# Block order in the first feed-forward tile after a gMLP pass, and the schedule that prefetches the feed-forward weights at the end of that pass

A Trainium2 kernel in raw Bass for eight cores, reviewed for correctness before it was run.

## The reference

~~~python
import jax, jax.numpy as jnp
from jax import lax
import numpy as np
D_MODEL = 1024
BATCH = 4
SEQ = 8192
DEPTH = 4
N_MIXERS = 2
EPS = 1e-6
CHUNK = 128
A_WIDTH = 2 * D_MODEL
A_GROUPS = 8
A_GROUP_DIM = A_WIDTH // A_GROUPS
B_WINDOWS = (2, 4, 8, 16)
B_GROUPS = len(B_WINDOWS)
B_WIDTH = D_MODEL
B_GROUP_DIM = B_WIDTH // B_GROUPS
D_FF = ((8 * D_MODEL + 3 * 256 - 1) // (3 * 256)) * 256
N_A_LAYERS = (DEPTH + 1) // 2
N_B_LAYERS = DEPTH // 2
kernel_name = 'hybrid_gmlp_pool_swiglu_trunk'
def rmsnorm(x, g):
    xf = x.astype(jnp.float32)
    y = xf * lax.rsqrt(jnp.mean(xf * xf, axis=-1, keepdims=True) + EPS)
    return (y * g.astype(jnp.float32)).astype(x.dtype)
def layernorm(x, g, b):
    xf = x.astype(jnp.float32)
    mu = jnp.mean(xf, axis=-1, keepdims=True)
    xc = xf - mu
    var = jnp.mean(xc * xc, axis=-1, keepdims=True)
    y = xc * lax.rsqrt(var + EPS) * g.astype(jnp.float32) + b.astype(jnp.float32)
    return y.astype(x.dtype)
def mixer_a(h, w_in, ln_g, ln_b, w_s, b_s, w_out):
    bsz, s, _ = h.shape
    z = jax.nn.gelu(h @ w_in, approximate=False)
    u, v = jnp.split(z, 2, axis=-1)
    v = layernorm(v, ln_g, ln_b)
    n_chunks = s // CHUNK
    v = v.reshape(bsz, n_chunks, CHUNK, A_GROUPS, A_GROUP_DIM)
    u = u.reshape(bsz, n_chunks, CHUNK, A_GROUPS, A_GROUP_DIM)
    causal = jnp.tril(jnp.ones((CHUNK, CHUNK), dtype=bool))
    w = jnp.where(causal[None], w_s, jnp.zeros_like(w_s))
    sv = jnp.einsum('gts,bnsgd->bntgd', w, v)
    sv = sv + jnp.transpose(b_s)[None, None, :, :, None]
    gated = (u * sv).reshape(bsz, s, A_WIDTH)
    return gated @ w_out
def mixer_b(h, w_in, w_grp, scale, w_out):
    bsz, s, _ = h.shape
    p = h @ w_in
    pf = p.astype(jnp.float32)
    cs = jnp.cumsum(pf, axis=1)
    cs0 = jnp.concatenate([jnp.zeros((bsz, 1, B_WIDTH), jnp.float32), cs], axis=1)
    t = jnp.arange(s)
    pooled = []
    for g, win in enumerate(B_WINDOWS):
        lo, hi = g * B_GROUP_DIM, (g + 1) * B_GROUP_DIM
        c = cs0[..., lo:hi]
        c_pad = jnp.concatenate([jnp.zeros((bsz, win - 1, B_GROUP_DIM), jnp.float32), c], axis=1)
        total = c[:, 1:] - c_pad[:, :s]
        count = jnp.minimum(t + 1, win).astype(jnp.float32)
        pooled.append(total / count[None, :, None] - pf[..., lo:hi])
    pooled = jnp.stack(pooled, axis=2)
    mixed = jnp.einsum('bsgd,gde->bsge', pooled, w_grp.astype(jnp.float32))
    mixed = mixed.reshape(bsz, s, B_WIDTH) * scale.astype(jnp.float32)
    return mixed.astype(h.dtype) @ w_out
def swiglu(h, w_gate, w_up, w_down):
    return (jax.nn.silu(h @ w_gate) * (h @ w_up)) @ w_down
def setup_inputs(seed: int = 0) -> dict:
    key = jax.random.key(seed)
    ks = jax.random.split(key, 20)
    f32 = jnp.float32
    d = D_MODEL
    x = jax.random.normal(ks[0], (BATCH, SEQ, d), f32)
    a_w_in = jax.random.normal(ks[1], (N_A_LAYERS, d, 2 * A_WIDTH), f32) * d ** -0.5
    a_ln_g = 1.0 + 0.02 * jax.random.normal(ks[2], (N_A_LAYERS, A_WIDTH), f32)
    a_ln_b = 0.02 * jax.random.normal(ks[3], (N_A_LAYERS, A_WIDTH), f32)
    a_w_s = jnp.tril(jax.random.normal(ks[4], (N_A_LAYERS, A_GROUPS, CHUNK, CHUNK), f32) * CHUNK ** -0.5)
    a_b_s = 1.0 + 0.1 * jax.random.normal(ks[5], (N_A_LAYERS, A_GROUPS, CHUNK), f32)
    a_w_out = jax.random.normal(ks[6], (N_A_LAYERS, A_WIDTH, d), f32) * A_WIDTH ** -0.5
    b_w_in = jax.random.normal(ks[7], (N_B_LAYERS, d, B_WIDTH), f32) * d ** -0.5
    b_w_grp = jax.random.normal(ks[8], (N_B_LAYERS, B_GROUPS, B_GROUP_DIM, B_GROUP_DIM), f32) * B_GROUP_DIM ** -0.5
    b_scale = 1.0 + 0.1 * jax.random.normal(ks[9], (N_B_LAYERS, B_WIDTH), f32)
    b_w_out = jax.random.normal(ks[10], (N_B_LAYERS, B_WIDTH, d), f32) * B_WIDTH ** -0.5
    mix_pre_g = 1.0 + 0.02 * jax.random.normal(ks[11], (DEPTH, d), f32)
    mix_post_g = 1.0 + 0.02 * jax.random.normal(ks[12], (DEPTH, d), f32)
    ffn_pre_g = 1.0 + 0.02 * jax.random.normal(ks[13], (DEPTH, d), f32)
    ffn_post_g = 1.0 + 0.02 * jax.random.normal(ks[14], (DEPTH, d), f32)
    ffn_w_gate = jax.random.normal(ks[15], (DEPTH, d, D_FF), f32) * d ** -0.5
    ffn_w_up = jax.random.normal(ks[16], (DEPTH, d, D_FF), f32) * d ** -0.5
    ffn_w_down = jax.random.normal(ks[17], (DEPTH, D_FF, d), f32) * D_FF ** -0.5
    return {'x': x, 'a_w_in': a_w_in, 'a_ln_g': a_ln_g, 'a_ln_b': a_ln_b,
            'a_w_s': a_w_s, 'a_b_s': a_b_s, 'a_w_out': a_w_out,
            'b_w_in': b_w_in, 'b_w_grp': b_w_grp, 'b_scale': b_scale, 'b_w_out': b_w_out,
            'mix_pre_g': mix_pre_g, 'mix_post_g': mix_post_g,
            'ffn_pre_g': ffn_pre_g, 'ffn_post_g': ffn_post_g,
            'ffn_w_gate': ffn_w_gate, 'ffn_w_up': ffn_w_up, 'ffn_w_down': ffn_w_down}
def reference(x, a_w_in, a_ln_g, a_ln_b, a_w_s, a_b_s, a_w_out,
              b_w_in, b_w_grp, b_scale, b_w_out,
              mix_pre_g, mix_post_g, ffn_pre_g, ffn_post_g,
              ffn_w_gate, ffn_w_up, ffn_w_down):
    for i in range(DEPTH):
        j = i // N_MIXERS
        h = rmsnorm(x, mix_pre_g[i])
        if i % N_MIXERS == 0:
            m = mixer_a(h, a_w_in[j], a_ln_g[j], a_ln_b[j], a_w_s[j], a_b_s[j], a_w_out[j])
        else:
            m = mixer_b(h, b_w_in[j], b_w_grp[j], b_scale[j], b_w_out[j])
        x = x + rmsnorm(m, mix_post_g[i])
        h = rmsnorm(x, ffn_pre_g[i])
        f = swiglu(h, ffn_w_gate[i], ffn_w_up[i], ffn_w_down[i])
        x = x + rmsnorm(f, ffn_post_g[i])
    return x
~~~

## The kernel before

This version read memory that it had not written, or went out of bounds:

~~~text
RuntimeError: Attempt to read data for sbuf tensor U_60 (id: 23) accessed memory that's potentially conflicting with
  - G_56 (line 196, 
~~~

~~~python
import numpy as np
import concourse.bass as bass
import concourse.mybir as mybir
from concourse.bass_utils import run_bass_kernel_spmd
F32 = mybir.dt.float32
BF16 = mybir.dt.bfloat16
I32 = mybir.dt.int32
AF = mybir.ActivationFunctionType
ALU = mybir.AluOpType
AX = mybir.AxisListType
NCORES = 8
D = 1024
KC = 8
T = 512
NCHUNK = 33
SKIP = 31
DFF = 2816
NJ = DFF // 128
NJP = NJ // 2
EPS = 1e-6
MAGIC = float(0x5F3759DF)
GC_LNG, GC_LNB, GC_BSC, GC_N = 0, 32, 64, 80
BASE = 16512
PIECE = 8192
W_BYTES = 135168
DN_OFF = NJP * PIECE
class Op:
    __slots__ = ("eng", "fn", "deps", "sig", "sigidx", "dsem", "dval", "pos", "gidx", "clk", "ckey")
    def __init__(self, eng, fn, dsem=None, dval=0):
        self.eng = eng
        self.fn = fn
        self.deps = []
        self.sig = False
        self.sigidx = 0
        self.dsem = dsem
        self.dval = dval
class Sched:
    ENGS = ("pe", "act", "dve", "pool", "sp")
    def __init__(self):
        self.ops = {e: [] for e in self.ENGS}
        self.res = {}
        self.dma_count = {}
        self.eclk = {e: {} for e in self.ENGS}
        self.gcount = 0
    def add(self, eng, fn, reads=(), writes=(), dsem=None, after=()):
        if dsem is not None:
            self.dma_count[dsem] = self.dma_count.get(dsem, 0) + 16
            op = Op(eng, fn, dsem, self.dma_count[dsem])
            op.ckey = ("dma", id(dsem))
            op.pos = op.dval
        else:
            op = Op(eng, fn)
            op.ckey = eng
            op.pos = len(self.ops[eng]) + 1
        self.gcount += 1
        op.gidx = self.gcount
        deps = {id(d): d for d in after}
        res = self.res
        for k in reads:
            rec = res.get(k)
            if rec is not None and rec[0] is not None:
                deps[id(rec[0])] = rec[0]
        for k in writes:
            rec = res.get(k)
            if rec is not None:
                if rec[0] is not None:
                    deps[id(rec[0])] = rec[0]
                for r in rec[1].values():
                    deps[id(r)] = r
        cand = []
        for d in deps.values():
            if d is op:
                continue
            if d.dsem is None and op.dsem is None and d.eng == eng and eng == "pe":
                continue
            cand.append(d)
        ek = self.eclk[eng]
        cand.sort(key=lambda d: -d.gidx)
        for d in cand:
            if ek.get(d.ckey, 0) >= d.pos:
                continue
            op.deps.append(d)
            for k, v in d.clk.items():
                if ek.get(k, 0) < v:
                    ek[k] = v
        clk = dict(ek)
        clk[op.ckey] = op.pos
        op.clk = clk
        rkey = op.ckey if op.dsem is None else (op.ckey, op.pos)
        for k in reads:
            rec = res.get(k)
            if rec is None:
                res[k] = [None, {rkey: op}]
            else:
                rec[1][rkey] = op
        for k in writes:
            res[k] = [op, {}]
        self.ops[eng].append(op)
        return op
    def emit(self, nc, engsem):
        for e in self.ENGS:
            for op in self.ops[e]:
                for d in op.deps:
                    if d.dsem is None:
                        d.sig = True
        for e in self.ENGS:
            n = 0
            for op in self.ops[e]:
                if op.dsem is None and op.sig:
                    n += 1
                    op.sigidx = n
        ops = self.ops
        def run(eng_name, eng):
            seen = {}
            for op in ops[eng_name]:
                need = {}
                for d in op.deps:
                    if d.dsem is not None:
                        sem, val = d.dsem, d.dval
                    else:
                        sem, val = engsem[d.eng], d.sigidx
                    k = id(sem)
                    if k not in need or need[k][1] < val:
                        need[k] = (sem, val)
                for k, (sem, val) in need.items():
                    if seen.get(k, 0) < val:
                        eng.wait_ge(sem, val)
                        seen[k] = val
                inst = op.fn(eng)
                if op.dsem is not None:
                    inst.then_inc(op.dsem, 16)
                elif op.sig:
                    inst.then_inc(engsem[eng_name], 1)
        with nc.Block() as block:
            @block.tensor
            def _(e):
                run("pe", e)
            @block.scalar
            def _(e):
                run("act", e)
            @block.vector
            def _(e):
                run("dve", e)
            @block.gpsimd
            def _(e):
                run("pool", e)
            @block.sync
            def _(e):
                run("sp", e)
                for sem, cnt in self.dma_count.items():
                    e.wait_ge(sem, cnt)
def split_chunks(n):
    sizes = {0: [4] * (n // 4), 1: [4] * (n // 4 - 2) + [3] * 3, 2: [4] * (n // 4 - 1) + [3] * 2,
             3: [4] * (n // 4) + [3]}[n % 4]
    out = []
    c = 0
    for s in sizes:
        out.append(list(range(c, c + s)))
        c += s
    return out
class Tile_:
    def __init__(self, pidx, kind, layer, i, chunks, last):
        self.pidx, self.kind, self.layer, self.i = pidx, kind, layer, i
        self.chunks, self.last = chunks, last
        self.n = len(chunks) * 128
def build_nc():
    nc = bass.Bass("TRN2", target_bir_lowering=False)
    S = Sched()
    def dram(name, shape, dt=F32, kind="ExternalInput"):
        return nc.dram_tensor(name, list(shape), dt, kind=kind).ap()
    x_in = dram("x_in", [NCHUNK, 128, D])
    y_out = dram("y_out", [NCHUNK, 128, D], kind="ExternalOutput")
    xs = nc.dram_tensor("xs", [NCHUNK, 128, D], F32).ap()
    hs = nc.dram_tensor("hs", [NCHUNK, 128, D], BF16).ap()
    w_gu = dram("w_gu", [4, NJP, 128, 4096])
    w_dn = dram("w_dn", [4, 128, NJ * D])
    w_av = dram("w_av", [2, 4, 128, 4096])
    w_au = dram("w_au", [2, 4, 128, 4096])
    w_ao = dram("w_ao", [2, 128, 16 * D])
    w_bi = dram("w_bi", [2, 128, KC * D])
    w_bo = dram("w_bo", [2, 128, KC * D])
    w_bg = dram("w_bg", [2, 128, 4 * 2 * 256])
    gains = dram("gains", [16, D])
    gvec_d = dram("gvec", [128, GC_N])
    wsT_d = dram("a_w_sT", [2, 128, 1024])
    bs_d = dram("a_b_s", [2, 1024])
    maskT_d = dram("maskT", [128, 128])
    ident_d = dram("ident", [128, 128])
    pm_d = dram("poolm", [128, 3 * 512])
    KG = 256
    class Buf:
        def __init__(self, name, off, cols, dt):
            self.esz = 2 if dt == BF16 else 4
            self.off = off
            self.cols = cols
            self.t = nc.alloc_sbuf_tensor_at(name, [128, cols], dt, offset=BASE + off)
        def v(self, c0=0, n=None):
            if n is None:
                n = self.cols - c0
            return self.t[:, c0:c0 + n]
        def k(self, c0=0, n=None):
            if n is None:
                n = self.cols - c0
            lo = self.off + c0 * self.esz
            hi = lo + n * self.esz
            return tuple(range(lo // KG, (hi + KG - 1) // KG))
    o = W_BYTES
    NXR, NHB, NST = 4, 2, 8
    XR = [Buf("XR%d" % i, o + i * 4096, 1024, F32) for i in range(NXR)]
    o += NXR * 4096
    HB = [Buf("HB%d" % i, o + i * 2048, 1024, BF16) for i in range(NHB)]
    o += NHB * 2048
    TMP = Buf("TMP", o, 1024, F32)
    MSA = [Buf("MSA%d" % i, o + i * 2048, 512, F32) for i in range(2)]
    o += 4096
    GPRE = Buf("GPRE", o, 1024, F32)
    o += 4096
    GPOST = Buf("GPOST", o, 1024, F32)
    o += 4096
    H = [Buf("H%d" % i, o + i * 8192, 4096, BF16) for i in range(2)]
    o += 16384
    GREG = o
    G = Buf("G", GREG, NJ * T, BF16)
    SG = Buf("SG", GREG + 24576, 512, F32)
    XP = [Buf("XP%d" % i, GREG + i * 4096, 1024, F32) for i in range(2)]
    U = Buf("U", GREG + 8192, 16 * T, BF16)
    MSA.append(Buf("MSA2", GREG + 24576, 512, F32))
    NP = 3
    PL = [Buf("PL%d" % i, GREG + 12288 + i * 2048, 1024, BF16) for i in range(NP)]
    P = [Buf("P%d" % i, GREG + 12288 + (NP + i) * 2048, 1024, BF16) for i in range(NP)]
    HBX = HB + [Buf("HB%d" % i, GREG + 10240 - 2048 * (i - 2), 1024, BF16) for i in range(2, 5)]
    o += 26624
    ONE = Buf("ONE", o, 128, BF16)
    o += 256
    IDN = Buf("IDN", o, 128, BF16)
    o += 256
    GV = Buf("GV", o, GC_N, F32)
    o += 512
    LN = Buf("LN", o, 64, F32)
    o += 256
    ST = [Buf("ST%d" % i, o + i * 64, 16, F32) for i in range(NST)]
    o += NST * 64
    assert BASE + o <= 229344, o
    GU = [Buf("GU%d" % i, i * PIECE, 4096, BF16) for i in range(NJP)]
    DN = Buf("DN", DN_OFF, NJ * D, BF16)
    WV = [Buf("WV%d" % i, 16384 + i * PIECE, 4096, BF16) for i in range(4)]
    WU = [Buf("WU%d" % i, 49152 + i * PIECE, 4096, BF16) for i in range(4)]
    WO = Buf("WO", 81920, 16 * D, BF16)
    BIAS = Buf("BIAS", 0, 2048, F32)
    BSB = Buf("BSB", 4096, 1024, F32)
    WSM = Buf("WSM", 8192, 1024, BF16)
    WSA = [Buf("WSA%d" % i, b, 1024, F32) for i, b in enumerate((GREG + 16384, 10240))]
    GP0 = Buf("GP0", 10240, 1024, F32)
    MASK = Buf("MASK", 14336, 128, F32)
    V = [Buf("V%d" % i, 114688 + i * 4096, 2048, BF16) for i in range(4)]
    JV = Buf("JV", 131072, 2048, BF16)
    JK = Buf("JK", 131072, 1024, BF16)
    IDF = Buf("IDF", 131072, 128, F32)
    WGF = Buf("WGF", 0, 2048, F32)
    WGT = Buf("WGT", 8192, 2048, BF16)
    WBO = Buf("WBO", 12288, KC * D, BF16)
    PM = Buf("PM", 49152, 3 * 512, BF16)
    WBI = Buf("WBI", 57344, KC * D, BF16)
    W2 = Buf("W2", 73728, KC * D, BF16)
    ps = nc.alloc_psum_tensor("ps", [128, 4096], F32)
    engsem = {e: nc.alloc_semaphore("sem_" + e) for e in ("pe", "act", "dve", "pool")}
    sems = {}
    def sem(name):
        if name not in sems:
            sems[name] = nc.alloc_semaphore("s_" + name)
        return sems[name]
    def dma(q, name, out, in_, reads, writes, after=()):
        return S.add(q, lambda e: e.dma_start(out=out, in_=in_), reads, writes, dsem=sem(name), after=after)
    def mm(out, lhsT, rhs, start, stop, reads, writes):
        return S.add("pe", lambda e: e.matmul(out, lhsT=lhsT, rhs=rhs, start=start, stop=stop), reads, writes)
    def act(out, in_, func, reads, writes, scale=None, accum=None):
        kw = {}
        if scale is not None:
            kw["scale"] = scale
        if accum is not None:
            kw["accum_out"] = accum
        return S.add("act", lambda e: e.activation(out=out, in_=in_, func=func, **kw), reads, writes)
    def dve(fn, reads, writes):
        return S.add("dve", fn, reads, writes)
    def kb(b, n=1):
        return tuple(("ps", b + i) for i in range(n))
    def bank(b, n=512):
        return ps[:, b * 512:b * 512 + n]
    rot = {"b": 0, "st": 0, "hb": 0, "nhb": NHB}
    def single():
        b = rot["b"]
        rot["b"] = (b + 1) % 8
        return b
    def pair():
        if rot["b"] % 2:
            rot["b"] = (rot["b"] + 1) % 8
        b = rot["b"]
        rot["b"] = (b + 2) % 8
        return b
    def stat():
        rot["st"] = (rot["st"] + 1) % NST
        return rot["st"]
    def hbuf():
        rot["hb"] = (rot["hb"] + 1) % rot["nhb"]
        return rot["hb"]
    passes = [("A", 0), ("F", 0), ("B", 1), ("F", 1), ("A", 2), ("F", 2), ("B", 3), ("F", 3)]
    npass = len(passes)
    tiles = []
    for pidx, (kind, layer) in enumerate(passes):
        cs = split_chunks(NCHUNK)
        for i, c in enumerate(cs):
            tiles.append(Tile_(pidx, kind, layer, i, c, i == len(cs) - 1))
    for i, t in enumerate(tiles):
        t.idx = i
        t.h = H[i % 2]
    first = tiles[0]
    pre_list = [(t, c) for t in tiles for c in t.chunks if t.pidx == 0]
    post_list = [(t, c) for t in tiles for c in t.chunks]
    def gain_row(pidx, post):
        kind, layer = passes[pidx][0], passes[pidx][1]
        return (8 if kind == "F" else 0) + (4 if post else 0) + layer
    def load_gain(buf, name, r, after=()):
        dma("sp", name, buf.v(), gains[r].partition_broadcast(128), (), buf.k(), after)
    last = {"pe": None, "t": 0, "tr": None, "wl": None}
    cnt = {"xp": len(first.chunks), "xr": 0, "pre": 0, "post": 0}
    def xp_load(after=()):
        q = cnt["xp"]
        if q >= len(pre_list):
            return
        cnt["xp"] = q + 1
        b = XP[q % 2]
        dma("sp", "xp%d" % (q % 2), b.v(), x_in[pre_list[q][1]], (), b.k(), after)
    def xr_load(after=()):
        q = cnt["xr"]
        if q >= len(post_list):
            return None
        cnt["xr"] = q + 1
        t, c = post_list[q]
        b = XR[q % NXR]
        if t.pidx == 0:
            return dma("sp", "xr%d" % (q % NXR), b.v(), x_in[c], (), b.k(), after)
        return dma("sp", "xr%d" % (q % NXR), b.v(), xs[c], (("xs", c),), b.k(), after)
    def rstd(s, w):
        b, ks = ST[s], (("st", s),)
        x, y, c = b.v(2, w), b.v(4, w), b.v(6, w)
        dve(lambda e: e.tensor_scalar(out=x, in0=b.v(0, w), scalar1=EPS * 256.0, scalar2=None, op0=ALU.add), ks, ks)
        dve(lambda e: e.tensor_scalar(out=y.bitcast(I32), in0=x.bitcast(I32), scalar1=-0.5, scalar2=MAGIC,
                                      op0=ALU.mult, op1=ALU.add), ks, ks)
        for a in (3.0, 12.0):
            if w == 1:
                dve(lambda e: e.scalar_tensor_tensor(out=c, in0=y, scalar=y, in1=x, op0=ALU.mult, op1=ALU.mult),
                    ks, ks)
            else:
                dve(lambda e: e.tensor_tensor(out=c, in0=y, in1=y, op=ALU.mult), ks, ks)
                dve(lambda e: e.tensor_tensor(out=c, in0=c, in1=x, op=ALU.mult), ks, ks)
            dve(lambda e, a=a: e.scalar_tensor_tensor(out=y, in0=c, scalar=a, in1=y, op0=ALU.subtract,
                                                      op1=ALU.mult, reverse0=True), ks, ks)
    def square(src, keys, junk, s, col):
        return act(junk.v(), src, AF.Square, keys, junk.k() + (("st", s),), scale=0.5, accum=ST[s].v(col, 1))
    def normed(xb, gain, hb, s, col):
        r = ST[s].v(4 + col, 1)
        dve(lambda e: e.scalar_tensor_tensor(out=hb.v(), in0=xb.v(), scalar=r, in1=gain.v(), op0=ALU.mult,
                                             op1=ALU.mult), xb.k() + gain.k() + (("st", s),), hb.k())
    def hcols(t, ci):
        o_ = t.h.v().rearrange("p (k t) -> p k t", k=KC)[:, :, ci * 128:(ci + 1) * 128]
        return o_, tuple(x for k in range(KC) for x in t.h.k(k * T + ci * 128, 128))
    def pre0():
        q = cnt["pre"]
        cnt["pre"] = q + 1
        t, c = pre_list[q]
        xb = XR[q] if t is first else XP[q % 2]
        hb = HB[hbuf()]
        s = stat()
        op = square(xb.v(), xb.k(), hb if t is first else JK, s, 0)
        rstd(s, 1)
        normed(xb, GP0, hb, s, 0)
        if t.idx > 1:
            o_, keys = hcols(t, t.chunks.index(c))
            S.add("sp", lambda e: e.dma_start_transpose(out=o_, in_=hb.v()), hb.k(), keys,
                  dsem=sem("tr%d_%d" % (t.idx % 2, t.chunks.index(c))))
        if t is not first:
            xp_load()
        return op, hb
    def tr0(t, ci, hb):
        o_, keys = hcols(t, ci)
        b = single()
        pb = bank(b).bitcast(BF16)
        for k in range(KC):
            p_, i_ = pb[:, k * 128:(k + 1) * 128], hb.v(k * 128, 128)
            S.add("pe", lambda e, p_=p_, i_=i_: e.transpose(p_, i_, IDN.v()), hb.k(k * 128, 128) + IDN.k(), kb(b))
        return act(o_, pb.rearrange("p (k t) -> p k t", k=KC), AF.Copy, kb(b), keys)
    hq = []
    def hload(i):
        if i - 1 < len(tiles):
            hall(tiles[i - 1])
        if i < len(tiles) and tiles[i].pidx > 0:
            for ci in range(len(tiles[i].chunks)):
                hq.append((tiles[i], ci))
    def hone():
        t, ci = hq.pop(0)
        o_, keys = hcols(t, ci)
        in_ = hs[t.chunks[ci]]
        last["tr"] = S.add("sp", lambda e: e.dma_start_transpose(out=o_, in_=in_), (("hs", t.chunks[ci]),), keys,
                           dsem=sem("hl%d_%d" % (t.idx % 2, ci)),
                           after=[last["wl"]] if last["wl"] is not None else [])
    def hstep():
        if hq:
            hone()
        if hq and hq[0][0].idx <= last["t"] + 1:
            hone()
    def hall(t):
        while hq and hq[0][0] is t:
            hone()
    pending = []
    def finish(s, col, hb, i):
        q, t, c = pending.pop(0)
        xb = XR[q % NXR]
        if t.pidx < npass - 1:
            normed(xb, GPRE, hb, s, col)
            dma("sp", "hs%d" % i, hs[c], hb.v(), hb.k(), (("hs", c),))
        xr_load()
        if q + 1 < len(post_list) and post_list[q + 1][0].pidx != t.pidx and t.pidx + 2 < npass:
            load_gain(GPRE, "gpre", gain_row(t.pidx + 2, False))
    def flush():
        if not pending:
            return
        q, t, c = pending[0]
        s, i = stat(), hbuf()
        if t.pidx < npass - 1:
            square(XR[q % NXR].v(), XR[q % NXR].k(), JK if t.kind == "A" and not t.last else HBX[i], s, 0)
            rstd(s, 1)
        finish(s, 0, HBX[i], i)
    def post(b):
        q = cnt["post"]
        cnt["post"] = q + 1
        t, c = post_list[q]
        xb, s, i = XR[q % NXR], stat(), hbuf()
        pv = bank(b, 1024)
        two = bool(pending) and pending[0][1].pidx < npass - 1
        jk = JK if t.kind == "A" else HBX[i]
        square(pv, kb(b, 2), jk, s, 0)
        if two:
            o_ = XR[pending[0][0] % NXR]
            square(o_.v(), o_.k(), jk, s, 1)
        rstd(s, 2 if two else 1)
        r = ST[s].v(4, 1)
        dve(lambda e: e.scalar_tensor_tensor(out=TMP.v(), in0=pv, scalar=r, in1=GPOST.v(), op0=ALU.mult,
                                             op1=ALU.mult), kb(b, 2) + GPOST.k() + (("st", s),), TMP.k())
        dve(lambda e: e.tensor_tensor(out=xb.v(), in0=TMP.v(), in1=xb.v(), op=ALU.add), TMP.k() + xb.k(), xb.k())
        if t.pidx == npass - 1:
            dma("sp", "st%d" % (q % NXR), y_out[c], xb.v(), xb.k(), ())
        else:
            dma("sp", "st%d" % (q % NXR), xs[c], xb.v(), xb.k(), (("xs", c),))
        if pending:
            finish(s, 1, HBX[i], i)
        if q + 1 < len(post_list) and post_list[q + 1][0].pidx != t.pidx:
            load_gain(GPOST, "gpost", gain_row(t.pidx + 1, True))
        pending.append((q, t, c))
        if t.kind != "B" and not (t.kind == "A" and t.last):
            hstep()
    deferred = []
    todo = []
    def wload(name, buf, c0, n, ap, after=()):
        after = list(after) + ([last["tr"]] if last["tr"] is not None else [])
        last["wl"] = dma("pool", name, buf.v(c0, n), ap, (), buf.k(c0, n), after)
        return last["wl"]
    def ld_gu(l, jp, after=()):
        return wload("gu%d" % jp, GU[jp], 0, 4096, w_gu[l, jp], after)
    def ld_dn(l, q, after=()):
        n = min(4096, NJ * D - q * 4096)
        wload("dn%d" % q, DN, q * 4096, n, w_dn[l][:, q * 4096:q * 4096 + n], after)
    def ld_v(j, q, after=()):
        return wload("av%d" % q, WV[q], 0, 4096, w_av[j, q], after)
    def ld_u(j, q, after=()):
        return wload("au%d" % q, WU[q], 0, 4096, w_au[j, q], after)
    def ld_o(j, q, after=()):
        wload("ao%d" % q, WO, q * 4096, 4096, w_ao[j][:, q * 4096:(q + 1) * 4096], after)
    def ld_bi(j, q):
        wload("bi%d" % q, WBI, q * 4096, 4096, w_bi[j][:, q * 4096:(q + 1) * 4096])
    def ld_bo(j, q):
        wload("bo%d" % q, WBO, q * 4096, 4096, w_bo[j][:, q * 4096:(q + 1) * 4096])
    def ld_b(j, jp):
        if jp == 0:
            dma("sp", "wgf", WGF.v(), w_bg[j], (), WGF.k())
        elif jp in (4, 5):
            ld_bo(j, jp - 4)
        elif jp == 7:
            wload("pm", PM, 0, 1536, pm_d)
        elif jp in (8, 9):
            ld_bi(j, jp - 8)
    def ld_ws(j):
        dma("sp", "ws", WSA[j].v(), wsT_d[j], (), WSA[j].k())
        dma("sp", "mask", MASK.v(), maskT_d, (), MASK.k())
    def ld_bs(j):
        dma("sp", "bs", BSB.v(), bs_d[j].partition_broadcast(128), (), BSB.k())
    def next_pass(t):
        return passes[t.pidx + 1] if t.pidx + 1 < npass else None
    def project(lhs, lkeys, nk, rhs, rkeys):
        b = pair()
        for k in range(nk):
            for hf in range(2):
                last["pe"] = mm(bank(b + hf), lhs(k), rhs(k, hf), k == 0, k == nk - 1, lkeys(k) + rkeys(k, hf), kb(b + hf))
        return b
    def run_deferred():
        if deferred:
            deferred.pop(0)()
    def run_todo(op):
        if todo:
            todo.pop(0)([op])
    def tile_f(t):
        last["t"] = t.idx
        rot["nhb"] = NHB
        l, n, h = t.layer, t.n, t.h
        np_ = next_pass(t) if t.last else None
        order = list(range(NJ))
        if t.i == 0 and passes[t.pidx - 1][0] == "A":
            order = list(range(4, 20)) + list(range(0, 4)) + list(range(20, NJ))
        hall(t)
        for jn, j in enumerate(order):
            jp, jj = divmod(j, 2)
            b = pair()
            for hf in range(2):
                for k in range(KC):
                    c0 = hf * 2048 + k * 256 + jj * 128
                    pe = mm(bank(b + hf, n), GU[jp].v(c0, 128), h.v(k * T, n), k == 0, k == KC - 1,
                            GU[jp].k(c0, 128) + h.k(k * T, n), kb(b + hf))
            act(SG.v(0, n), bank(b, n), AF.Silu, kb(b), SG.k(0, n))
            o_, a_, s_ = G.v(j * T, n), bank(b + 1, n), SG.v(0, n)
            dve(lambda e, o_=o_, a_=a_, s_=s_: e.tensor_tensor(out=o_, in0=a_, in1=s_, op=ALU.mult),
                kb(b + 1) + SG.k(0, n), G.k(j * T, n))
            if np_ is not None and jj == 1:
                if np_[0] == "A":
                    if jp == 1:
                        ld_ws(np_[1] // 2)
                        ld_bs(np_[1] // 2)
                    elif 2 <= jp < 6:
                        ld_v(np_[1] // 2, jp - 2)
                else:
                    ld_b(np_[1] // 2, jp)
            if jn == 2 and not deferred:
                flush()
            if jn % 2 == 1:
                run_todo(pe)
                run_deferred()
        hload(t.idx + 2)
        if np_ is not None and np_[0] == "A":
            hall(tiles[t.idx + 2])
        for ci in range(len(t.chunks)):
            b = project(lambda k: G.v(k * T + ci * 128, 128), lambda k: G.k(k * T + ci * 128, 128), NJ,
                        lambda k, hf: DN.v(k * D + hf * 512, 512), lambda k, hf: DN.k(k * D + hf * 512, 512))
            if np_ is not None and np_[0] == "A":
                for q in range(4 * ci // 3, min(4, 4 * (ci + 1) // 3)):
                    ld_u(np_[1] // 2, q, [last["pe"]])
            post(b)
    def setup_ws(j):
        dve(lambda e: e.tensor_tensor(
            out=WSM.v().rearrange("p (g t) -> p g t", g=8), in0=WSA[j].v().rearrange("p (g t) -> p g t", g=8),
            in1=MASK.v().unsqueeze(1).broadcast_to([128, 8, 128]), op=ALU.mult), WSA[j].k() + MASK.k(), WSM.k())
    def setup_bias(j):
        b = pair()
        for hf in range(2):
            mm(bank(b + hf), ONE.v(), WSM.v(hf * 512, 512), True, True, ONE.k() + WSM.k(hf * 512, 512), kb(b + hf))
        for fc in range(16):
            g = fc // 2
            dve(lambda e, fc=fc, g=g: e.scalar_tensor_tensor(
                out=BIAS.v(fc * 128, 128), in0=ps[:, b * 512 + g * 128:b * 512 + (g + 1) * 128],
                scalar=GV.v(GC_LNB + j * 16 + fc, 1), in1=BSB.v(g * 128, 128), op0=ALU.mult, op1=ALU.add),
                kb(b, 2) + GV.k() + BSB.k(g * 128, 128), BIAS.k(fc * 128, 128))
    def ln_v(lo, hi):
        n = hi - lo
        kr = tuple(("ln", i) for ci in range(lo, hi) for i in (4 * ci, 4 * ci + 1, 4 * ci + 2, 4 * ci + 3, 16 + ci))
        ks = tuple(("lnc", ci) for ci in range(lo, hi))
        def c(i):
            return LN.v(i + lo, n)
        def op(fn, reads=()):
            dve(fn, ks + reads, ks)
        op(lambda e: e.tensor_reduce(out=c(20), in_=LN.v(4 * lo, 4 * n).rearrange("p (c v) -> p c v", v=4),
                                     axis=AX.X, op=ALU.add), kr)
        op(lambda e: e.tensor_scalar(out=c(20), in0=c(20), scalar1=1.0 / 2048.0, scalar2=None, op0=ALU.mult))
        op(lambda e: e.scalar_tensor_tensor(out=c(24), in0=c(20), scalar=256.0, in1=c(20), op0=ALU.mult,
                                            op1=ALU.mult))
        op(lambda e: e.scalar_tensor_tensor(out=c(28), in0=c(16), scalar=256.0 / 2048.0, in1=c(24), op0=ALU.mult,
                                            op1=ALU.subtract), kr)
        op(lambda e: e.tensor_scalar(out=c(28), in0=c(28), scalar1=0.0, scalar2=EPS * 256.0, op0=ALU.max,
                                     op1=ALU.add))
        op(lambda e: e.tensor_scalar(out=c(32).bitcast(I32), in0=c(28).bitcast(I32), scalar1=-0.5, scalar2=MAGIC,
                                     op0=ALU.mult, op1=ALU.add))
        for a in (3.0, 12.0):
            op(lambda e: e.tensor_tensor(out=c(36), in0=c(32), in1=c(32), op=ALU.mult))
            op(lambda e: e.tensor_tensor(out=c(36), in0=c(36), in1=c(28), op=ALU.mult))
            op(lambda e, a=a: e.scalar_tensor_tensor(out=c(32), in0=c(36), scalar=a, in1=c(32), op0=ALU.subtract,
                                                     op1=ALU.mult, reverse0=True))
        for i in range(lo, hi):
            dve(lambda e, i=i: e.tensor_scalar(out=V[i].v(), in0=V[i].v(), scalar1=LN.v(20 + i, 1),
                                               scalar2=LN.v(32 + i, 1), op0=ALU.subtract, op1=ALU.mult),
                V[i].k() + ks, V[i].k())
    def out_a(t, ci):
        return project(lambda k: U.v(k * T + ci * 128, 128), lambda k: U.k(k * T + ci * 128, 128), 16,
                       lambda k, hf: WO.v(k * D + hf * 512, 512), lambda k, hf: WO.k(k * D + hf * 512, 512))
    def tile_a(t, prev):
        last["t"] = t.idx
        j, n, h = t.layer // 2, t.n, t.h
        nch = len(t.chunks)
        np_ = next_pass(t) if t.last else None
        npre = len(tiles[t.idx + 1].chunks) if t.pidx == 0 and not t.last else 0
        hall(t)
        if t.i == 0 and t.idx:
            setup_ws(j)
        def v_block(ci, vb):
            b = single()
            for k in range(KC):
                mm(bank(b), h.v(k * T + ci * 128, 128), WV[vb].v(k * 512, 512), k == 0, k == KC - 1,
                   h.k(k * T + ci * 128, 128) + WV[vb].k(k * 512, 512), kb(b))
            return act(V[ci].v(vb * 512, 512), bank(b), AF.Gelu, kb(b),
                       V[ci].k(vb * 512, 512) + (("ln", ci * 4 + vb),), accum=LN.v(ci * 4 + vb, 1))
        def v_square(ci):
            act(JV.v(), V[ci].v(), AF.Square, V[ci].k(), JV.k() + (("ln", 16 + ci),), accum=LN.v(16 + ci, 1))
        if t.idx == 0:
            hb = [pre0()[1]]
            for vb in range(4):
                for ci in range(nch):
                    if vb == 0:
                        if ci > 0 and ci + 1 < nch:
                            hb.append(pre0()[1])
                        tr0(t, ci, hb[ci])
                        if ci == 0:
                            hb.append(pre0()[1])
                    op = v_block(ci, vb)
                    if vb == 3:
                        v_square(ci)
            setup_ws(j)
            setup_bias(j)
            ln_v(0, nch)
        else:
            npl = len(prev.chunks) if prev is not None else 0
            done = 0
            share = {0: (0,) * nch, 3: (1, 2) + (0,) * (nch - 2), 4: (1, 2, 1) + (0,) * (nch - 3)}[npre]
            if t.idx == 1:
                share = (0, 0, 2, 2)
            for ci in range(nch):
                for vb in range(4):
                    op = v_block(ci, vb)
                v_square(ci)
                if prev is None:
                    ld_o(j, ci, [op])
                    if ci == 0:
                        flush()
                if ci == 1 and t.i == 0:
                    setup_bias(j)
                want = ((ci + 1) * npl) // nch
                if t.idx == 1 and ci < nch - 1:
                    want = max(0, ci - 1)
                while done < want:
                    b = out_a(prev, done)
                    done += 1
                    if done == want:
                        if ci == nch - 2:
                            ln_v(0, nch - 1)
                        elif ci == nch - 1:
                            ln_v(nch - 1, nch)
                    post(b)
                for _ in range(share[ci]):
                    pre0()
            if prev is None:
                ln_v(0, nch)
        if np_ is not None:
            for q in range(2, 6):
                ld_gu(np_[1], q)
        def sp(fc):
            g = fc // 2
            b = single()
            for ci in range(nch):
                mm(bank(b)[:, ci * 128:(ci + 1) * 128], V[ci].v(fc * 128, 128), WSM.v(g * 128, 128), True, True,
                   V[ci].k(fc * 128, 128) + WSM.k(g * 128, 128), kb(b))
            m = MSA[fc % 3]
            o3 = m.v(0, n).rearrange("p (c t) -> p c t", c=nch)
            a3 = bank(b, n).rearrange("p (c t) -> p c t", c=nch)
            b3 = BIAS.v(fc * 128, 128).unsqueeze(1).broadcast_to([128, nch, 128])
            dve(lambda e: e.scalar_tensor_tensor(out=o3, in0=a3, scalar=GV.v(GC_LNG + j * 16 + fc, 1), in1=b3,
                                                 op0=ALU.mult, op1=ALU.add),
                kb(b) + GV.k() + BIAS.k(fc * 128, 128), m.k(0, n))
            u = U.v(fc * T, n)
            dve(lambda e: e.tensor_tensor(out=u, in0=m.v(0, n), in1=u, op=ALU.mult),
                m.k(0, n) + U.k(fc * T, n), U.k(fc * T, n))
        hb1 = []
        lag = 8 if t.i == 0 else 3
        nsp = 0
        for fc in range(16):
            ub, uq = divmod(fc, 4)
            b = single()
            for k in range(KC):
                c0 = k * 512 + uq * 128
                mm(bank(b, n), WU[ub].v(c0, 128), h.v(k * T, n), k == 0, k == KC - 1,
                   WU[ub].k(c0, 128) + h.k(k * T, n), kb(b))
            op = act(U.v(fc * T, n), bank(b, n), AF.Gelu, kb(b), U.k(fc * T, n))
            while nsp <= fc - lag or (nsp < fc and nsp < 16 - (15 - fc) * 2 - 2):
                sp(nsp)
                nsp += 1
            if fc == 2 and prev is not None:
                flush()
            if t.idx == 0 and fc in (5, 8, 11, 14):
                hb1.append(pre0()[1])
            if t.idx == 0 and fc in (8, 11, 14):
                tr0(tiles[1], (fc - 8) // 3, hb1[(fc - 8) // 3])
            if np_ is not None and fc % 4 == 3:
                ld_gu(np_[1], 6 + fc // 4)
        while nsp < 16:
            sp(nsp)
            nsp += 1
        if t.idx == 0:
            tr0(tiles[1], 3, hb1[3])
        hload(t.idx + 2)
        if np_ is None:
            return
        for q in (3, 4):
            ld_dn(np_[1], q)
        for q in (0, 1):
            ld_gu(np_[1], q)
        ld_dn(np_[1], 5)
        def rest(a):
            ld_gu(np_[1], 10, a)
            for q in range(3):
                ld_dn(np_[1], q)
        todo.extend([lambda a: None] * nch + [rest])
        def last_out(ci):
            post(out_a(t, ci))
        for ci in range(nch):
            deferred.append(lambda ci=ci: last_out(ci))
    def setup_g(j):
        for g in range(4):
            for eb in range(2):
                c0 = (g * 2 + eb) * 256
                dve(lambda e, c0=c0, g=g, eb=eb: e.tensor_scalar(
                    out=WGT.v(c0, 256), in0=WGF.v(c0, 256), scalar1=GV.v(GC_BSC + j * 8 + g * 2 + eb, 1),
                    scalar2=None, op0=ALU.mult), WGF.k(c0, 256) + GV.k(), WGT.k(c0, 256))
    def setup_w2():
        for d in range(8):
            g, db = divmod(d, 2)
            b = pair()
            for eb in range(2):
                c0 = (g * 2 + eb) * 256 + db * 128
                for hf in range(2):
                    r0 = (g * 2 + eb) * D + hf * 512
                    mm(bank(b + hf), WGT.v(c0, 128), WBO.v(r0, 512), eb == 0, eb == 1,
                       WGT.k(c0, 128) + WBO.k(r0, 512), kb(b + hf))
            o_, i_ = W2.v(d * D, D), bank(b, 1024)
            if d % 2:
                act(o_, i_, AF.Copy, kb(b, 2), W2.k(d * D, D))
            else:
                dve(lambda e, o_=o_, i_=i_: e.tensor_copy(out=o_, in_=i_), kb(b, 2), W2.k(d * D, D))
    def out_b(c):
        pl = PL[c % NP]
        return project(lambda k: pl.v(k * 128, 128), lambda k: pl.k(k * 128, 128), KC,
                       lambda k, hf: W2.v(k * D + hf * 512, 512), lambda k, hf: W2.k(k * D + hf * 512, 512))
    def tile_b(t):
        last["t"] = t.idx
        j, h = t.layer // 2, t.h
        np_ = next_pass(t)
        hall(t)
        if t.i == 0:
            rot["nhb"] = len(HBX)
            setup_g(j)
            wl.extend([lambda a, q=q: ld_dn(np_[1], q, a) for q in range(3)])
            wl.extend([lambda a, q=q: ld_gu(np_[1], q, a) for q in range(6)])
        for ci, c in enumerate(t.chunks):
            b = pair()
            for k in range(KC):
                for hf in range(2):
                    mm(bank(b + hf), h.v(k * T + ci * 128, 128), WBI.v(k * D + hf * 512, 512), k == 0, k == KC - 1,
                       h.k(k * T + ci * 128, 128) + WBI.k(k * D + hf * 512, 512), kb(b + hf))
            op = act(P[c % NP].v(), bank(b, 1024), AF.Copy, kb(b, 2), P[c % NP].k())
            if ci == len(t.chunks) - 1:
                hload(t.idx + 2)
                if t.last:
                    for q in (7, 8):
                        ld_gu(np_[1], q)
            if c == 0:
                flush()
            elif c == 1:
                setup_w2()
            if c > 0:
                post(out_b(c - 1))
            if ci == 0:
                hall(tiles[t.idx + 1])
            if wl and (ci == 1 or c == 2):
                wl.pop(0)([op])
            b = pair()
            pm = 1024 if c == 0 else 0
            pc, pp = P[c % NP], P[(c - 1) % NP]
            for fc in range(8):
                g = fc // 2
                o_ = ps[:, b * 512 + fc * 128:b * 512 + (fc + 1) * 128]
                mm(o_, pc.v(fc * 128, 128), PM.v(pm + g * 128, 128), True, c == 0,
                   pc.k(fc * 128, 128) + PM.k(), kb(b + fc // 4))
                if c > 0:
                    mm(o_, pp.v(fc * 128, 128), PM.v(512 + g * 128, 128), False, True,
                       pp.k(fc * 128, 128) + PM.k(), kb(b + fc // 4))
            act(PL[c % NP].v(), bank(b, 1024), AF.Copy, kb(b, 2), PL[c % NP].k())
        if not t.last:
            return
        deferred.append(lambda c=c: post(out_b(c)))
        ld_gu(np_[1], 6)
        todo.append(lambda a: None)
        def rest(a):
            for q in (9, 10):
                ld_gu(np_[1], q, a)
            for q in (3, 4, 5):
                ld_dn(np_[1], q, a)
        todo.append(rest)
    wl = []
    def first_loads(after, us):
        dma("sp", "ws", WSA[0].v(), wsT_d[0], (), WSA[0].k(), after)
        dma("sp", "mask", MASK.v(), maskT_d, (), MASK.k())
        dma("sp", "gv", GV.v(), gvec_d, (), GV.k())
        ld_bs(0)
        for _ in range(2):
            xp_load([us[0]])
        load_gain(GPOST, "gpost", gain_row(0, True), [us[2]])
        load_gain(GPRE, "gpre", gain_row(1, False), [us[3]])
    dve(lambda e: e.memset(ONE.v(), 1.0), (), ONE.k())
    act(JV.v(1024, 1), ONE.v(0, 1), AF.Square, ONE.k(), JV.k(1024, 1))
    xr_load()
    load_gain(GP0, "gp0", gain_row(0, False))
    dma("sp", "idn", IDF.v(), ident_d, (), IDF.k())
    dve(lambda e: e.tensor_copy(out=IDN.v(), in_=IDF.v()), IDF.k(), IDN.k())
    gate = xr_load()
    for hf in range(2):
        op = wload("av0h%d" % hf, WV[0], hf * 2048, 2048, w_av[0, 0][:, hf * 2048:(hf + 1) * 2048], [gate])
    for _ in range(2):
        xr_load([op])
    for q in range(1, 4):
        op = ld_v(0, q)
    first_loads([op], [ld_u(0, q) for q in range(4)])
    for q in range(4):
        ld_o(0, q)
    last["wl"] = None
    for t in tiles:
        prev = tiles[t.idx - 1] if t.i > 0 else None
        if t.kind == "A":
            tile_a(t, prev)
        elif t.kind == "F":
            tile_f(t)
        else:
            tile_b(t)
    flush()
    S.emit(nc, engsem)
    return nc
def _host_consts():
    s = np.arange(128)[:, None]
    t = np.arange(128)[None, :]
    maskT = (s <= t).astype(np.float32)
    wins = (2, 4, 8, 16)
    pm = np.zeros((3, 128, 4, 128), np.float32)
    for g, w in enumerate(wins):
        band = ((s <= t) & (s > t - w)).astype(np.float32)
        pm[0, :, g, :] = band / w - np.eye(128, dtype=np.float32)
        bandp = ((s - 128) > (t - w)).astype(np.float32)
        pm[1, :, g, :] = bandp / w
        cnt = np.minimum(t + 1, w).astype(np.float32)
        pm[2, :, g, :] = band / cnt - np.eye(128, dtype=np.float32)
    return maskT, pm.reshape(3, 128, 512)
def _cols(v):
    return np.ascontiguousarray(v.reshape(-1, 128).T)
def _rows(w, n):
    return np.ascontiguousarray(w.reshape(n, 128, -1).transpose(1, 0, 2)).reshape(128, -1)
_NC_CACHE = {}
def _get_nc():
    if "nc" not in _NC_CACHE:
        _NC_CACHE["nc"] = build_nc()
    return _NC_CACHE["nc"]
def _make_in_maps(x, a_w_in, a_ln_g, a_ln_b, a_w_s, a_b_s, a_w_out, b_w_in, b_w_grp, b_scale, b_w_out,
                  mix_pre_g, mix_post_g, ffn_pre_g, ffn_post_g, ffn_w_gate, ffn_w_up, ffn_w_down):
    f = np.float32
    maskT, pm = _host_consts()
    gv = np.zeros((128, GC_N), f)
    for j in range(2):
        gv[:, GC_LNG + j * 16:GC_LNG + j * 16 + 16] = _cols(np.asarray(a_ln_g[j], f))
        gv[:, GC_LNB + j * 16:GC_LNB + j * 16 + 16] = _cols(np.asarray(a_ln_b[j], f))
        gv[:, GC_BSC + j * 8:GC_BSC + j * 8 + 8] = _cols(np.asarray(b_scale[j], f))
    gains = np.concatenate([np.asarray(a, f) for a in (mix_pre_g, mix_post_g, ffn_pre_g, ffn_post_g)], 0)
    wsT = np.ascontiguousarray(np.transpose(np.asarray(a_w_s, f), (0, 3, 1, 2))).reshape(2, 128, 1024)
    bs = np.ascontiguousarray(np.asarray(a_b_s, f)).reshape(2, 1024)
    gu = np.stack([np.asarray(ffn_w_gate, f).reshape(4, KC, 128, NJP, 256),
                   np.asarray(ffn_w_up, f).reshape(4, KC, 128, NJP, 256)], 0)
    w_gu = np.ascontiguousarray(gu.transpose(1, 4, 3, 0, 2, 5)).reshape(4, NJP, 128, 4096)
    w_dn = np.stack([_rows(np.asarray(ffn_w_down[l], f), NJ) for l in range(4)])
    ain = np.asarray(a_w_in, f).reshape(2, KC, 128, 8, 512).transpose(0, 3, 2, 1, 4)
    w_au = np.ascontiguousarray(ain[:, 0:4]).reshape(2, 4, 128, 4096)
    w_av = np.ascontiguousarray(ain[:, 4:8]).reshape(2, 4, 128, 4096)
    w_ao = np.stack([_rows(np.asarray(a_w_out[j], f), 16) for j in range(2)])
    w_bi = np.stack([_rows(np.asarray(b_w_in[j], f), KC) for j in range(2)])
    w_bo = np.stack([_rows(np.asarray(b_w_out[j], f), KC) for j in range(2)])
    bg = np.asarray(b_w_grp, f).reshape(2, 4, 256, 2, 128)
    w_bg = np.ascontiguousarray(bg.transpose(0, 4, 1, 3, 2)).reshape(2, 128, 2048)
    shared = {"w_gu": w_gu, "w_dn": w_dn, "w_av": w_av, "w_au": w_au, "w_ao": w_ao, "w_bi": w_bi, "w_bo": w_bo,
              "w_bg": w_bg, "gains": gains, "gvec": gv, "a_w_sT": wsT, "a_b_s": bs, "maskT": maskT,
              "ident": np.eye(128, dtype=f)}
    pm_mid = pm.copy()
    pm_mid[2] = pm_mid[0]
    pms = [np.ascontiguousarray(np.transpose(a[[0, 1, 2]], (1, 0, 2))).reshape(128, 1536) for a in (pm, pm_mid)]
    in_maps = []
    for core in range(NCORES):
        b, half = core // 2, core % 2
        start = half * SKIP * 128
        xw = np.ascontiguousarray(x[b, start:start + NCHUNK * 128, :])
        m = dict(shared)
        m["x_in"] = xw.reshape(NCHUNK, 128, D)
        m["poolm"] = pms[half]
        in_maps.append(m)
    return in_maps
def kernel(**inputs):
    inputs = {k: np.asarray(v) for k, v in inputs.items()}
    x = inputs["x"].astype(np.float32, copy=False)
    B, Sq, _ = x.shape
    in_maps = _make_in_maps(**inputs)
    nc = _get_nc()
    res = run_bass_kernel_spmd(nc, in_maps, core_ids=list(range(NCORES)))
    out = np.empty((B, Sq, D), np.float32)
    for core in range(NCORES):
        b, half = core // 2, core % 2
        y = res.results[core]["y_out"].reshape(NCHUNK * 128, D)
        lo = NCHUNK * 128 if half else 0
        out[b, lo:lo + (NCHUNK - 2 * half) * 128, :] = y[2 * half * 128:]
    return out
~~~

## The change

The last gMLP tile defers its output projections into the first feed-forward tile, so `U` must stay intact until those projections have read it. The new order computes the eight `G` blocks that lie below `U` first (4–7, then 0–3), and only then the blocks that reuse `U`'s bytes. The gate/up prefetch follows the new order of use: piece 6 as soon as `WU[0]` is free, then pieces 0, 1, 7, 8, 9 and the upper part of the down weights once the gMLP tile has finished. The rest follows after the deferred projections.

~~~diff
--- before.py
+++ after.py
@@ -513,9 +513,9 @@
         l, n, h = t.layer, t.n, t.h
         np_ = next_pass(t) if t.last else None
         order = list(range(NJ))
         if t.i == 0 and passes[t.pidx - 1][0] == "A":
-            order = list(range(4, 20)) + list(range(0, 4)) + list(range(20, NJ))
+            order = list(range(4, 8)) + list(range(0, 4)) + list(range(8, NJ))
         hall(t)
         for jn, j in enumerate(order):
             jp, jj = divmod(j, 2)
             b = pair()
@@ -701,23 +701,22 @@
             if t.idx == 0 and fc in (5, 8, 11, 14):
                 hb1.append(pre0()[1])
             if t.idx == 0 and fc in (8, 11, 14):
                 tr0(tiles[1], (fc - 8) // 3, hb1[(fc - 8) // 3])
-            if np_ is not None and fc % 4 == 3:
-                ld_gu(np_[1], 6 + fc // 4)
+            if np_ is not None and fc == 3:
+                ld_gu(np_[1], 6)
         while nsp < 16:
             sp(nsp)
             nsp += 1
         if t.idx == 0:
             tr0(tiles[1], 3, hb1[3])
         hload(t.idx + 2)
         if np_ is None:
             return
-        for q in (3, 4):
+        for q in (0, 1, 7, 8, 9):
+            ld_gu(np_[1], q)
+        for q in (3, 4, 5):
             ld_dn(np_[1], q)
-        for q in (0, 1):
-            ld_gu(np_[1], q)
-        ld_dn(np_[1], 5)
         def rest(a):
             ld_gu(np_[1], 10, a)
             for q in range(3):
                 ld_dn(np_[1], q)
~~~

## The check

The check is the build for the chip, then a run in the instruction-level simulator with its race detector on. The run must end, and the outputs must be finite and agree with the reference within bounds. The ways it can end:

A. it passes
B. a data race: two accesses to the same memory (SBUF, PSUM or DRAM) that nothing orders, a PSUM bank conflict among them
C. a semaphore race: a wait that different increments can meet, or an increment or clear that is not ordered with a wait and can change what the wait sees
D. deadlock or hang: instructions wait on each other for ever, whether the build finds the cycle, the simulator stops, or the run times out
E. NaN or inf turns up in an output or on the way
F. wrong values: finite, but they differ from the reference by more than the check allows
G. a read of memory that was never written or still holds another tile's data, or an access out of bounds
H. the build refuses the kernel: no space, an operand or instruction that the hardware rules do not allow, or a check of the builder such as low-precision accumulation
I. the chip stops the program with an error

## The review, before the run

**U against G, the reported fault.** `G` starts at GREG with 1024 bytes per block. `U` covers GREG+8192 to GREG+24576, so blocks 8 to 21 overlap it. 33 chunks split into six tiles of 4 and three of 3, so the last gMLP tile defers three projections. `if jn % 2 == 1:` runs them at jn = 1, 3, 5. The old order wrote block 8 at jn = 4, before the third projection. The new order writes it at jn = 8. Even four deferred projections would end at jn = 7. Closed.

**Gate/up pieces against their old owners.**
- GU2–5 cover `WV`; they load after every `v_block`. Safe.
- GU6 covers `WU[0]`, whose last reader is fc = 3, emitted before `ld_gu(np_[1], 6)`. Safe.
- GU7–9 cover `WU[1..3]` and load after the U loop. Safe.
- GU0 and GU1 cover `BIAS`, `WSM`, `GP0` and `MASK`. All sixteen `sp` calls and all `pre0` calls precede them. Safe.
- GU10 and DN pieces 0–2 cover `WO`. They sit in `rest`, which is fourth in `todo` and runs at jn = 7, after the last `WO` read at jn = 5. GU10 is first needed at jn = 20. Safe.

**Down pieces 3, 4, 5.** `DN_OFF` is 11 × 8192 = 90112. Pieces 3 and 4 occupy 114688–131072, which is `V`; the `sp` calls have finished with it. Piece 5 is elements 20480–22527, at bytes 131072–135168. That range also holds `JV` and `JK`.

`JK` is not dead at that point. `for q in (3, 4, 5):` issues the piece 5 load at the end of `tile_a`, before the deferred closures run. Each closure calls `post(out_a(t, ci))`, and `post` takes its tile from `post_list`, still the last gMLP tile. `jk = JK if t.kind == "A" else HBX[i]` therefore selects `JK`. `square(pv, kb(b, 2), jk, s, 0)` writes 1024 bf16 elements at 131072–133120, exactly `DN` row block k = 20.

The scheduler orders this faithfully and so does not help. The load owns keys 512–527. The square writes keys 512–519, waits for that load, and becomes the last writer. The down projection's matmuls at k = 20 then wait for the square and read its junk as weights. Nothing reloads piece 5: `rest` fetches only GU10 and DN 0–2.

`flush` avoids this with `JK if t.kind == "A" and not t.last else HBX[i]`; `post` has no such condition. The old code also loaded piece 5 before the deferred posts. Its `U` fault came earlier, at jn = 5, and would have hidden this one. The pattern matches the reported error: bytes written through one tensor, overwritten through an alias, then read through the first. The simulator should refuse the read of `DN` at k = 20 of the first feed-forward tile. Without that check the values would be badly wrong, since 128 of 2816 down rows would hold scaled squares.

**Semaphores and deadlock.** Dependencies always point to operations added earlier, and each engine issues in that order, so no cycle exists. DMA waits use cumulative multiples of 16. A later load on the same named semaphore is ordered behind the previous one through its buffer, or, for `ws`, whose loads go to `WSA[0]` and `WSA[1]`, through the earlier users of the bytes it overwrites. The transpose and pool-load chain (`last["tr"]`, `last["wl"]`) is unchanged.

**PSUM.** Banks rotate under per-bank keys. The new order changes only which blocks use which pair. Every gate/up accumulation starts with `k == 0`.

**Space.** The layout ends at 16512 + 212736 = 229248, under the asserted 229344. No shape or dtype changed.

**Other aliases.** `BIAS` over `BSB` writes each piece only after its last read; fc = 15 is exactly in place. `SG` and `MSA2` are used in different phases. `XP` under blocks 0–7 is finished before the feed-forward pass.

**Least trust:** `JK` inside `post` for the last gMLP tile, against the early load of DN piece 5.

A 4%, B 2%, C 1%, D 1%, E 1%, F 7%, G 82%, H 1%, I 1%

Forecast: G

## The result

The version read memory that it had not written, or went out of bounds.

~~~text
RuntimeError: Attempt to read data for sbuf tensor DN_94 (id: 57) accessed memory that's potentially conflicting with
  - JK_116 (line 196, 
~~~

## The repair

A later version passed the same check. Against the failing version:

~~~diff
--- before.py
+++ after.py
@@ -437,7 +437,7 @@
         xb, s, i = XR[q % NXR], stat(), hbuf()
         pv = bank(b, 1024)
         two = bool(pending) and pending[0][1].pidx < npass - 1
-        jk = JK if t.kind == "A" else HBX[i]
+        jk = JK if t.kind == "A" and not t.last else HBX[i]
         square(pv, kb(b, 2), jk, s, 0)
         if two:
             o_ = XR[pending[0][0] % NXR]
~~~

## Why

The fault is two lines that each claim the same bytes at the end of a gMLP pass.

`DN` starts at `DN_OFF = NJP * PIECE`, which is 11 × 8192 = 90112. `ld_dn` with q = 5 loads elements 20480 to 22527, at bytes 131072 to 135168. `JK = Buf("JK", 131072, 1024, BF16)` covers bytes 131072 to 133120. That is exactly row block k = 20 of `DN`.

The order of events for the first gMLP pass follows from the code:

1. At the end of the last gMLP tile, `for q in (3, 4, 5):` followed by `ld_dn(np_[1], q)` loads piece 5. The writes of `JV` and `JK` that came before it in the code are finished with, so the load is correct at that moment.
2. The same function then queues `deferred.append(lambda ci=ci: last_out(ci))`, three times, because 33 chunks split into six tiles of four and three of three.
3. The first feed-forward tile runs those closures at jn = 1, 3 and 5. Each calls `post`, whose tile `t` comes from `post_list` and is still the last gMLP tile. `jk = JK if t.kind == "A" else HBX[i]` therefore picks `JK`.
4. `square(pv, kb(b, 2), jk, s, 0)` writes its unwanted elementwise output over `DN` row block 20. Where `two` holds, a second square writes there too.
5. The down projection of that feed-forward tile reads `DN.v(k * D + hf * 512, 512)`. At k = 20 the bytes were last written through `JK`, and the simulator refuses the read: `DN_94` against `JK_116`.

The kernel's scheduler keys its records by byte range, so it did see the alias. The square waits for the load and the matmul waits for the square. Everything is ordered, which is why the result is not a race. The order is simply one in which the weights are destroyed. Nothing loads piece 5 again for this feed-forward pass: `rest` fetches only GU10 and pieces 0 to 2 of `DN`.

The repair changes one line to `jk = JK if t.kind == "A" and not t.last else HBX[i]`. For the deferred posts the junk now goes to `HBX[i]`. `tile_f` has already set `rot["nhb"] = NHB`, so i is 0 or 1, and `HB0` and `HB1` lie above `W_BYTES`, outside all weight storage. When `finish` later writes the normalised row into the same buffer, the keys order it after the squares. This cures the fault, since row block 20 keeps its weights. The condition is the one `flush` already used.

The edits of the change did not create this fault. The old code also issued `ld_dn(np_[1], 5)` before the deferred posts, but it was refused earlier, at a read of `U`. There, block 8 of `G` was written at jn = 4 and the third deferred projection ran at jn = 5. The new order writes block 8 at jn = 8. The failing run no longer reports `U`, and the repaired version passes with that order unchanged. The new placement of the gate/up loads has no part in the `DN` failure.

Moving piece 5 into `rest`, which runs at jn = 7, would also put the load after the last deferred write through `JK`; not run. The message is cut off and gives no element index, so k = 20 comes from the offsets, not from the tool.

## On a chip

By the code, the harm would be real: the waits order load, square and matmul, so the first feed-forward tile would multiply by 128 down-projection rows holding scaled squares, and later tiles of the pass would use the same rows. The outputs would be wrong with nothing in the kernel to report it. No chip run is shown; not run.

## The review in hindsight

The review named both the letter and the cause. The deciding step was to take a piece that is loaded early, in the old code as in the new, compute its byte range (131072–135168), and ask which other names at those bytes still had a writer in code that runs later. That led through `deferred` to `post`, where `t` is still the gMLP tile.

The comparison with `flush`, which carries `and not t.last` where `post` does not, confirmed it and pointed at the very line the repair edits. The review also checked that the reported `U` fault was closed, by counting jn, before looking for the next one. It worked out as well that the scheduler would order the damage faithfully, which ruled out a race.

## What to carry to other kernels

When a checker stops at the first bad read, a change that cures that read may only uncover the next alias, so recheck every region that holds more than one name, not just the one in the message: here the next alias lay in the weight storage, away from `U` and `G`. For each early load into overlapped storage, list all writers of the aliasing names that run after it, deferred closures and scratch outputs of reductions included. A dependency tracker keyed by bytes orders such writes but does not save the data. Where two functions choose the same scratch buffer, compare their conditions.
